# A change to a kernel

A Trainium2 kernel in raw Bass. Each change is traced through the code before it is run; then its result is given, and at the end why.

## The inputs

From the reference program:

~~~python
D_MODEL = 1024
BATCH = 1
SEQ = 256
DEPTH = 2
HEAD_DIM = 64
MOBA_HEADS = 8
MOBA_BLOCK = 256
MOBA_TOPK = 3
SB_HEADS = 8
MLA_HEADS = 8
MLA_Q_LORA = 256
MLA_KV_LORA = 128
MLA_NOPE = 64
MLA_ROPE = 32
MLA_V = 64
MLA_QK = MLA_NOPE + MLA_ROPE
ROPE_THETA = 500000.0
PARTIAL_ROT = HEAD_DIM // 4
Q_BLOCK = 128
D_FF = 2816
N_BRANCH = 3
BRANCH_W = 512
N_SUB = 3
EPS = 1e-6
MOBA_W = MOBA_HEADS * HEAD_DIM
SB_W = SB_HEADS * HEAD_DIM
SPLIT_1 = 3 * MOBA_W
SPLIT_2 = SPLIT_1 + 3 * SB_W
SPLIT_3 = SPLIT_2 + MLA_Q_LORA
SPLIT_4 = SPLIT_3 + MLA_KV_LORA
SPLIT_5 = SPLIT_4 + MLA_ROPE
N_IN = SPLIT_5 + N_BRANCH * D_MODEL
CHUNK = 64
N_MIXERS = 2
N_LAYERS_A = (DEPTH + 1) // 2
N_LAYERS_B = DEPTH // 2
A_HEADS = 8
A_HEAD_DIM = 64
A_V_DIM = 2 * A_HEAD_DIM
T5_BUCKETS = 32
T5_MAX_DIST = 1024
B_HEADS = 16
B_HEAD_DIM = D_MODEL // B_HEADS
LEFT_CHUNKS = 8
BAND = (LEFT_CHUNKS + 1) * CHUNK
MAX_REL = 256
N_EXPERTS = 16
N_GROUPS = 4
E_PER_GROUP = N_EXPERTS // N_GROUPS
TOPK_GROUPS = 1
def setup_inputs(seed=0):
    out = dict(first_inputs(seed))
    for name, value in second_inputs(seed + 1).items():
        if name != "x":
            out[name + "_2"] = value
    return out
def setup_inputs(seed=0):
    import zlib
    import numpy as np
    out = dict(_drawn_inputs(seed))
    spreads = {}
    factors = {'mla_q_norm': 3.23,
     'ada_b_2': 4.241,
     'norm_mix_g_2': 8.0,
     'norm_ffn_g_2': 3.979,
     't5_bias_2': 3.646,
     'a_q_gain_2': 8.0,
     'a_k_gain_2': 8.0,
     'a_lambda_2': 3.836,
     'a_subln_g_2': 8.0,
     'b_q_gain_2': 8.0,
     'b_k_gain_2': 8.0,
     'b_rel_bias_2': 8.0}
    for name, (base, spread) in spreads.items():
        noise = np.random.default_rng([zlib.crc32(name.encode()), seed]).standard_normal(out[name].shape)
        drawn = base * np.exp(spread * noise) if base else spread * noise
        out[name] = __import__('jax').numpy.asarray(drawn.astype(out[name].dtype))
    for name, factor in factors.items():
        out[name] = (out[name] * factor).astype(out[name].dtype)
    return out
~~~

## The kernel

This version passes the check below. Parts that the changes do not touch are left out, as marked.

~~~python
from contextlib import ExitStack
import math
import numpy as np
import concourse.bass as bass
from concourse import mybir
F32 = mybir.dt.float32
F32R = mybir.dt.float32r
ACT = mybir.ActivationFunctionType
ALU = mybir.AluOpType
AX = mybir.AxisListType.X
P = 128
S = 256
NT = S // P
D = 1024
KT = D // P
DEPTH = 2
FF = 2816
HD = 64
NH = 8
W_BR = NH * HD
QL, KVL, ROPE, NOPE = 256, 128, 32, 64
# ... lines 22 to 24 left out
EXP, EF = 16, 512
# ... lines 26 to 38 left out
PARTS = 3
HEAD_CHUNKS = 16
NVEC = DEPTH * 9 + DEPTH * 6
SLICES = 3
UC = 2 * SLICES
# ... lines 44 to 47 left out
NSUB = DEPTH * 3 + DEPTH * 2
FFN_BLOCKS = FF // BLK
MOE_BLOCKS = EXP * EF // BLK
PROJ_W = 6 * 512 + QL + KVL + ROPE
MQ, MK = 1536, 2304
BRANCHES = (2, 0, 1)
SLOT_HEADS = 3 * NH
# ... lines 55 to 66 left out
    blocks, of = [("J", 1)], []
# ... lines 68 to 77 left out
    at = {}
    def use(*what):
        at[what] = len(at)
# ... lines 81 to 96 left out
        self.which, self.slots, self.fills, self.late = which, slots, fills, late
        self.maps = 16 // slots
        self.turns = {s: [] for s in range(slots)}
        for s, name, half in ((q_turns, "qT", 1), (k_turns, "kT", 1), (y_turns, "yT", 0)):
# ... lines 101 to 115 left out
BAND = Heads("b", 16, {0: [(6, 0), (6, 1)], 1: [(7, 0), (7, 1)], 2: [(8, 0), (8, 1)], 3: [(9, 0), (9, 1)], 4: [(10, 0)],
                       5: [(10, 1)], 6: [(11, 0)], 7: [(11, 1)], 11: [(12, 0)], 12: [(12, 1)]}, 4, 6, 9, None)
# ... lines 118 to 156 left out
    at = dict.fromkeys(kinds, 0)
    plan = []
    for step in steps:
# ... lines 160 to 228 left out
def build(nc, wstream, ada_stream, c_in, xin, const_in, vec_in, bgate_in, lam_in, rbias_in, t5_in, rel_in, rw_in, out):
    plan = make_plan()
# ... lines 231 to 241 left out
    with ExitStack() as ctx:
        def sb(name, shape, dt=F32):
            return ctx.enter_context(nc.sbuf_tensor(name, shape, dt))
        def sem(name):
            return ctx.enter_context(nc.semaphore(name))
# ... lines 247 to 252 left out
        tok = sb("tok", [P, NT, D])
        hT_at = nc.sbuf_base
        hT_hi = sb("hT_hi", [P, KT, S], F32R)
        hT_lo = sb("hT_lo", [P, KT, S], F32R)
# ... lines 257 to 274 left out
        end_hi = yT_hi[:, 2:4, :].rearrange("p a s -> p (a s)")
        end_lo = yT_lo[:, 2:4, :].rearrange("p a s -> p (a s)")
        tf_at = nc.sbuf_base
        tf = sb("tf", [P, 2, 512])
# ... lines 279 to 290 left out
        both = pair[:].rearrange("p a t c -> p a (t c)")
# ... lines 292 to 294 left out
        mod = sb("mod", [P, NVEC, KT])
        pick = nc.alloc_sbuf_tensor_at("pick", [P, 2, NT, 4, SLOTS], F32R, offset=nc.sbuf_base)
        c_row = sb("c_row", [P, D])
        ss = sb("ss", [P, 64])
        rs = sb("rs", [P, 64])
# ... lines 300 to 307 left out
        rw_hi = sb("rw_hi", [P, KT * EXP], F32R)
        rw_lo = sb("rw_lo", [P, KT * EXP], F32R)
# ... lines 310 to 316 left out
        logit_exp = rt[0:EXP].rearrange("p a c -> p (a c)")
        acc = ctx.enter_context(nc.psum_tensor("acc", [P, 4, 512], F32))
        gu = ctx.enter_context(nc.psum_tensor("gu", [P, 2, 512], F32))
        tr = ctx.enter_context(nc.psum_tensor("tr", [P, 2, 512], F32))
# ... lines 321 to 326 left out
        pe_used = sem("pe_used")
        tr_full = sem("tr_full")
        tr_free = sem("tr_free")
        th_ready = sem("th_ready")
        tf_ready = sem("tf_ready")
        sg_ready = sem("sg_ready")
        hid_ready = sem("hid_ready")
        rs_req = sem("rs_req")
        rs_done = sem("rs_done")
        acc_read = sem("acc_read")
        hi_part = sem("hi_part")
        x_part = sem("x_part")
        src_ready = sem("src_ready")
# ... lines 340 to 345 stand in the diff
        p_ready = sem("p_ready")
# ... lines 347 to 366 left out
        dve_up = sem("dve_up")
# ... lines 368 to 371 left out
        slice_sum = sem("slice_sum")
        sq_ready = sem("sq_ready")
        ada_done = sem("ada_done")
# ... lines 375 to 392 left out
        gate_made = sem("gate_made")
# ... lines 394 to 412 left out
        split_norms = [k for k in range(1, NSUB) if k < 3 * DEPTH or (k - 3 * DEPTH) % 2 == 0]
# ... lines 414 to 418 left out
        def halves_done(k):
# ... lines 420 to 425 stand in the diff
# ... lines 426 to 567 left out
        def _(act):
# ... lines 569 to 573 left out
            def hi_half(n, h):
                if h == 0:
                    act.wait_ge(landed[slots[n][0]], 16 * (slots[n][1] + 1))
                    act.wait_ge(pe_used, n + 1)
                c = slice(h * D, (h + 1) * D)
                ins = act.activation(w_hi[:, n % PARTS, c], stage[:, n % STAGES, c], ACT.Copy)
                ins.then_inc(hi_ready if h else hi_part, 1)
# ... lines 581 to 597 left out
            def squares(b, srcs):
                for i, (src, width) in enumerate(srcs):
                    ins = act.activation(tok[:, i % 2, 0:width], src, ACT.Square, scale=width ** -0.5,
                                         accum_out=ss[:, i:i + 1])
                    if i < len(srcs) - 1:
                        own(ins)
                ins.then_inc(rs_req, 1)
            def mean_square(request, at, halves, parts=None, read=None, full=None):
                if request > 1:
                    act.wait_ge(rs_req, request - 1)
                for h in range(2):
                    if parts:
                        act.wait_ge(x_ready if h else x_part, parts)
                    if full:
                        act.wait_ge(half_done, full - 1 + h)
                    ins = act.activation(both[:, h, :], halves[h], ACT.Square, scale=D ** -0.5,
                                         accum_out=ss[:, at + 8 * h:at + 8 * h + 1])
                    if h == 0 and read is not None:
                        ins.then_inc(read, 1)
# ... lines 617 to 627 stand in the diff
                        act.wait_ge(tr_full, b["u"] + r + 1)
                        src = tr[:, (b["u"] + r) % 2, :]
                    else:
                        act.wait_ge(tf_ready, b["tf"] + r + 1)
# ... lines 632 to 634 left out
                    act.activation(d, src[:, 0:w], ACT.Copy).then_inc(th_ready, 1)
            def ffn(b, nb, k):
                peeled, turns = block_order(nb)
                n0, g0 = b["n"], b["hid"]
                if k == 2:
                    act.activation(rw_hi[:], rw[:], ACT.Copy).then_inc(rwhi_ready, 1)
                    act.wait_ge(lam_dot, 1)
                    act.activation(lam_s[:, 2:4], lam_s[:, 0:2], ACT.Exp).then_inc(lam_exp, 1)
                if k == 2:
                    act.dma_start(z_mix[:, 0, :], c_in[1].partition_broadcast(P)).then_inc(c_ld, 16)
                if k == 3:
                    act.wait_ge(c_ld, 32)
                    act.activation(z_mix[:, 1, :], z_mix[:, 0, :], ACT.Silu).then_inc(c_ready, 1)
                def silu(g, i=0):
                    act.wait_ge(pe_used, n_b(g) + 1 + PARTS + STAGES * i)
                    if not isinstance(i, int) or g >= 1:
                        act.wait_ge(hid_ready, g0 + g + 2 * i)
                    first = isinstance(i, int) and g == 0
                    src = acc[:, 0:NT, 0:BLK] if first else gu[:, :, 0:BLK]
                    act.activation(pair[:, 0], src, ACT.Silu).then_inc(sg_ready, 1)
                def n_b(g):
                    return n0 + 1 if g == 0 else n0 + 3 * g
                def turn_hi(g, u, i=0):
                    act.wait_ge(tr_full, u + 1 + 2 * i)
                    if not isinstance(i, int) or g >= 1:
                        act.wait_ge(pe_used, n0 + 3 * g + 1 + 1 + PARTS + STAGES * i)
                    act.activation(hid_hi, tr[:, u % 2, :], ACT.Copy).then_inc(th_ready, 1)
                def block_(g, i=0):
                    if not isinstance(i, int) or g > 1:
                        hi(n0 + 3 * g - 1, i)
                    silu(g - 1, i)
                    hi(n0 + 3 * g, i)
                    hi(n0 + 3 * g + 1, i)
                    turn_hi(g - 1, hidden_turn(b["u"], g - 1), i)
                for g in range(1, 1 + peeled):
                    block_(g)
                with act.Fori(0, turns) as i:
                    block_(1 + peeled, i)
                    block_(2 + peeled, i)
                hi(n0 + 3 * nb - 1)
                silu(nb - 1)
                act.wait_ge(tr_full, hidden_turn(b["u"], nb - 1) + 1)
                act.wait_ge(pe_used, n0 + 1 + PARTS)
                act.activation(end_hi, tr[:, hidden_turn(b["u"], nb - 1) % 2, :], ACT.Copy).then_inc(th_ready, 1)
                ahead(n0 + 3 * nb)
# ... lines 680 to 936 left out
            def mixer(b, l):
# ... lines 938 to 1048 left out
                sigmoid(FILL_BLOCK[SLOT_HEADS - 3])
# ... lines 1050 to 1060 stand in the diff
            for t in range(NT):
                by_root(plan[0][1], 0, t)
            hi(0)
            for at, (step, b) in enumerate(plan):
                kind = step[0]
                if kind == "norm":
                    k = step[1]
# ... lines 1068 to 1077 stand in the diff
                        mean_square(norm_request(b, k, 1), 1, row_halves(1), NT * (k - 1) + 2)
# ... lines 1079 to 1096 stand in the diff
                    high(2)
                    if chunks:
                        hi(b["n"] + 2)
                    high(3)
                elif kind == "ffn" and not step[3]:
                    ffn(b, step[2], step[1])
                elif kind == "ffn":
                    l = (step[1] - 3 * DEPTH) // 2
                    act.wait_ge(count_ready, l + 1)
                    most = act.value_load(fullest_i[0:1, 0:1], min_val=0, max_val=S)
                    with act.If(most <= SLOTS):
                        moe(b, l)
# ... lines 1109 to 1115 stand in the diff
                    mixer(b, step[1])
                elif kind == "backT":
                    take_hi(b, 4, hT_hi, True)
                elif kind == "out":
                    for c in range(2, 4):
                        hi(b["n"] + c)
# ... lines 1122 to 1128 stand in the diff
                        act.activation((h_hi, h_lo)[part][:, t, half * 512:(half + 1) * 512], h_banks[j % 6],
                                       ACT.Copy).then_inc(h_ready, 1)
        @block.vector
        def _(dve):
            ups = 0
            turn, per_turn = 0, 0
            def own(ins):
                nonlocal ups
                ups += 1
                ins.then_inc(dve_up, 1)
                dve.wait_ge(dve_up, ups + per_turn * turn)
# ... lines 1140 to 1151 left out
            def lo_half(n, h, parts):
                dve.wait_ge(hi_ready, n + 1) if h else dve.wait_ge(hi_part, parts)
                c = slice(h * D, (h + 1) * D)
                ins = dve.tensor_tensor(w_lo[:, n % PARTS, c], stage[:, n % STAGES, c],
                                        w_hi[:, n % PARTS, c].bitcast(F32), ALU.subtract)
                if h:
                    ins.then_inc(chunk_ready, 1)
            def flat(ap):
                return ap.rearrange("p a b -> p (a b)")
            def take_lo(b, rounds, dst_hi, dst_lo, cols=None, width=(512, 512, 512, 512)):
                def rest(r):
                    dve.wait_ge(th_ready, b["th"] + r + 1)
                    w = width[r]
                    src = tf[:, (b["tf"] + r) % 2, 0:w] if cols else tr[:, (b["u"] + r) % 2, 0:w]
                    dve.tensor_tensor(flat(dst_lo[:, 2 * r:2 * r + w // S, :]), src,
                                      flat(dst_hi[:, 2 * r:2 * r + w // S, :]).bitcast(F32),
                                      ALU.subtract).then_inc(tr_free, 1)
# ... lines 1169 to 1175 left out
                            ins = dve.tensor_scalar(tf[:, (b["tf"] + r) % 2, a * S:(a + 1) * S],
                                                    tr[:, (b["u"] + r) % 2, a * S:(a + 1) * S], c0, c1, ALU.mult, op1)
# ... lines 1178 to 1196 left out
            def ada_bias(at, width, i=0):
# ... lines 1198 to 1201 left out
                else:
                    dst, bias = mod_flat[:, bass.ds(at + 2 * UC * i, width)], vec[:, bass.ds(base + 2 * UC * i, width)]
# ... lines 1204 to 1223 left out
            def late_gate():
# ... lines 1225 to 1229 left out
                dve.nop().then_inc(gate_made, 1)
            def factors(k):
                scale, gate = mods[:, k, 1, :], mods[:, k, 2, :]
# ... lines 1233 to 1235 left out
                ins = dve.scalar_tensor_tensor(scale, scale, 1.0, gain("pre"), ALU.add, ALU.mult)
                if 0 < k < 6:
                    own(dve.scalar_tensor_tensor(gate, gate, 1.0, gain("post"), ALU.add, ALU.mult))
                    if k % 3 != 1:
# ... lines 1240 to 1247 stand in the diff
                sg, hid = pair[:, 0], pair[:, 1]
# ... lines 1249 to 1253 left out
                def turn_lo(g, i=0, to=(hid_hi, hid_lo)):
                    dve.wait_ge(th_ready, th0 + g + 1 + 2 * i)
# ... lines 1256 to 1639 left out
            def mixer(b, l):
# ... lines 1641 to 1810 left out
                for s_ in range(SLOT_HEADS, len(MIX_FILL)):
# ... lines 1812 to 1817 stand in the diff
                if t == 0:
                    dve.wait_ge(gate_in, 16 * (k + 1))
                for h in range(2):
                    c = slice(512 * h, 512 * h + 512)
                    if k < 6:
                        dve.wait_ge(rs_req, resid_request(b, t)) if h else dve.wait_ge(acc_read, NT * k + t + 1)
                    elif t == 0:
                        dve.wait_ge(half_done, halves_done(k))
                    elif k % 2:
                        dve.wait_ge(whole_done, (k - 3 * DEPTH) // 2 + 1)
                    else:
                        dve.wait_ge(pe_used, b["n"] + PARTS)
                    dve.tensor_tensor(gated[:, c], acc[:, 2 * t + h, :], tok[:, 0, c], ALU.mult).then_inc(dve_up, 1)
                ups += 2
                if k < 6:
                    dve.wait_ge(rs_done, resid_request(b, t))
                if after:
                    dve.wait_ge(rs_done, norm_request(after, k + 1, 0))
                for h in range(2):
                    c = slice(512 * h, 512 * h + 512)
                    dve.wait_ge(dve_up, ups - 1 + h)
# ... lines 1839 to 1843 left out
                    ins.then_inc(x_ready if h else x_part, 1)
            factors(0)
            for at, (step, b) in enumerate(plan):
                kind = step[0]
                if kind == "norm":
                    k = step[1]
                    def scaled(r):
# ... lines 1851 to 1866 stand in the diff
                        dve.wait_ge(chunk_ready, b["n"])
                        dve.wait_ge(rs_done, norm_request(b, k, 0))
                        next_low(b["n"], 1)
# ... lines 1870 to 1877 stand in the diff
                    if k == 0 or not chunks:
                        if k == 0:
                            lo(0)
                        rest(0)
                        scaled(1)
                        scaled(2)
                        rest(1)
# ... lines 1885 to 1890 stand in the diff
                        scaled(1)
                        dve.wait_ge(rs_done, norm_request(b, k, 1))
                        lo_half(b["n"] + 1, 1, 0)
                        rest(1)
# ... lines 1895 to 1975 left out
        def _(pe):
            def mm3(dst, l_hi, l_lo, r_hi, r_lo, start, stop, signal=None):
                ins = pe.matmul(dst, l_hi, r_hi, start=start, stop=False, skip_group_check=True)
                if signal is not None:
                    ins.then_inc(signal, 1)
                pe.matmul(dst, l_hi, r_lo, start=False, stop=False, skip_group_check=True)
# ... lines 1982 to 2014 stand in the diff
                                            w_hi[:, s, k * 512:k * 512 + width], start=False, stop=r % 2 == 1 and k == 3,
# ... lines 2016 to 2023 stand in the diff
                s = n % PARTS
# ... lines 2025 to 2031 left out
                if t:
                    ins.then_inc(pe_used, 1)
            def last_rows(n, t, lhs):
                s = n % PARTS
                for h in range(2):
                    for k in range(2):
# ... lines 2038 to 2045 stand in the diff
                for k in ks:
                    l_hi, l_lo = lhs(k, t)
                    for h in range(2):
                        c = slice(k * D + h * 512, k * D + (h + 1) * 512)
                        ins = mm3(acc[:, 2 * t + h, :], l_hi, l_lo, w_hi[:, s, c], w_lo[:, s, c], False, last and k == 1)
                return ins
# ... lines 2052 to 2080 left out
            def low_rows(n, lhs):
# ... lines 2082 to 2088 left out
                ins.then_inc(pe_used, 1)
            def turn(u, srcs, i=0, per=0, scaled=None):
                if scaled is None:
                    pe.wait_ge(tr_free, u + 1 + per * i)
                else:
                    pe.wait_ge(tf_ready, scaled)
                for j, src in enumerate(srcs):
# ... lines 2096 to 2102 stand in the diff
                    first = isinstance(i, int) and g == 0
# ... lines 2104 to 2114 left out
                def block_(g, i=0):
                    up(n0 + 3 * g - 1, 0, g, i)
                    turn_hidden(g - 1, i)
# ... lines 2118 to 2124 stand in the diff
                for g in range(1, 1 + peeled):
# ... lines 2126 to 2134 left out
                def of(hi_part, lo_part):
                    return lambda k, t: tuple(v[:, (2 * k + t) * P:(2 * k + t + 1) * P] for v in (hi_part, lo_part))
                prev, last = n0 + 3 * g + 1, n0 + 3 * g + 2
# ... lines 2138 to 2141 left out
                row_part(prev, 0, (1,), of(hid_hi, hid_lo), False)
                pe.wait_ge(tr_free, hidden_turn(b["u"], g) + 1 + 2)
# ... lines 2144 to 2150 stand in the diff
                def bank(what):
# ... lines 2152 to 2263 left out
            def moe_dense(b):
# ... lines 2265 to 2286 left out
                def down(p, i, last):
                    pe.wait_ge(tr_free, u0 + 4 * p + 3 + 1 + 2 + 4 * i)
                    for h in range(2):
# ... lines 2290 to 2292 left out
                        for e in range(2):
                            for t in range(NT):
# ... lines 2295 to 2299 left out
                                if last and h == 1 and e == 1 and t == 0:
                                    ins.then_inc(half_done, 1)
                    ins.then_inc(whole_done if last else chunk_ready, 1 if last else PER_PAIR)
# ... lines 2303 to 2308 left out
                pe.nop().then_inc(pe_used, 3 * MOE_BLOCKS)
                for p in range(PAIRS):
                    expert_pair(p, last=p == PAIRS - 1)
                pe.wait_ge(whole_done, moe_first.index(n0) + 1)
# ... lines 2313 to 2319 stand in the diff
                    return b["u"] + hd.tr_at[what]
                def copied(*what):
                    pe.wait_ge(tr_free, u_of(*what) + 1 + 2)
                def half(c, t, dst, k0, first, last, ks=range(4)):
# ... lines 2324 to 2326 left out
                    for k in ks:
                        cols = slice(k * 512, (k + 1) * 512)
# ... lines 2329 to 2331 left out
                def take_turn(name, half, r):
                    at = 512 * half + 2 * r * P + (1024 if name == "kT" else 0)
                    if name == "yT":
                        if hd.which == "a":
                            pe.wait_ge(src_ready, b["src"] + 5 + half)
# ... lines 2337 to 2376 left out
                def out(s_):
# ... lines 2378 to 2385 left out
                        pe.wait_ge(fill_out[1], f0 + 3)
# ... lines 2387 to 2393 stand in the diff
                columns(n0 + 4, lambda t: acc[:, t, :], 0, 4, True, False)
# ... lines 2395 to 2418 left out
                last = hd.slots - 1
                out(last)
                pe.wait_ge(o_free, b["ov"] + last)
# ... lines 2422 to 2424 left out
                half(13, 1, acc[:, 2, :], 0, True, False).then_inc(pe_used, 1)
# ... lines 2426 to 2428 left out
                half(14, 0, acc[:, 1, :], 4, False, True, range(2, 4)).then_inc(half_used, 1)
# ... lines 2430 to 2436 stand in the diff
                def copied(*what):
                    pe.wait_ge(tr_free, u_of(*what) + 1 + 2)
                def part(c, t, dst, k0, ks, first, last):
# ... lines 2440 to 2442 left out
                    for k in ks:
                        cols = slice(k * 512, (k + 1) * 512)
# ... lines 2445 to 2480 left out
                def out(s_):
# ... lines 2482 to 2488 left out
# ... lines 2489 to 2495 stand in the diff
                columns(n0 + 4, lambda t: acc[:, t, :], 0, 4, True, False)
# ... lines 2497 to 2555 left out
                part(13, 1, acc[:, 2, :], 0, range(2, 4), False, False).then_inc(pe_used, 1)
# ... lines 2557 to 2561 left out
                chunk_wait(n0 + 15)
# ... lines 2563 to 2569 stand in the diff
                    return b["u"] + MIX_TR[what]
                def copied(*what):
                    pe.wait_ge(tr_free, u_of(*what) + 1 + 2)
                def half(c, t, dst, k0, first, last, src=(hT_hi, hT_lo)):
# ... lines 2574 to 2576 left out
                    for k in range(4):
                        cols = slice(k * 512, (k + 1) * 512)
                        ins = mm3(dst, *(v[:, k0 + k, t * P:(t + 1) * P] for v in src), w_hi[:, n % PARTS, cols],
                                  w_lo[:, n % PARTS, cols], first and k == 0, last and k == 3)
                    ins.then_inc(pe_used if t else half_used, 1)
                def up_q(t, pair_):
                    n = n0 + 4
                    for o, w in ((0, 512), (512, 256)):
                        for k in range(2):
                            cols = slice(k * 768 + o, k * 768 + o + w)
                            ins = mm3(pair_[:, o // 512, 0:w], yT_hi[:, k, t * P:(t + 1) * P], yT_lo[:, k, t * P:(t + 1) * P],
                                      w_hi[:, n % PARTS, cols], w_lo[:, n % PARTS, cols], k == 0, k == 1)
                    ins.then_inc(pe_used if t else half_used, 1)
                def up_kv(t, pair_):
                    n = n0 + 5
                    for h in range(2):
                        cols = slice(h * 512, h * 512 + 512)
                        ins = mm3(pair_[:, h, :], yT_hi[:, 2, t * P:(t + 1) * P], yT_lo[:, 2, t * P:(t + 1) * P],
                                  w_hi[:, n % PARTS, cols], w_lo[:, n % PARTS, cols], True, True)
                    ins.then_inc(pe_used if t else half_used, 1)
                def m_turns(r0):
# ... lines 2598 to 2604 stand in the diff
                turn(u_of("cT", 1), [proj[:, t, c0 + QL:c0 + QL + P] for t in range(NT)])
# ... lines 2606 to 2725 left out
                last = SLOT_HEADS - 1
# ... lines 2727 to 2735 left out
            pe.nop().then_inc(pe_used, PARTS)
            pe.wait_ge(ld, 16 * N_LD)
# ... lines 2738 to 2747 stand in the diff
                    most = pe.value_load(fullest_i[0:1, 0:1], min_val=0, max_val=S)
                    with pe.If(most <= SLOTS):
                        moe(b, l)
                    with pe.Else():
                        moe_dense(b)
# ... lines 2753 to 2761 stand in the diff
                        turn(b["u"] + r, merged(r))
                    last_fill()
                elif kind == "out":
                    def of(c):
                        return lambda k, t: tuple(v[:, 2 * c + k, t * P:(t + 1) * P] for v in (hT_hi, hT_lo))
# ... lines 2767 to 2773 left out
                    rows(b["n"] + 1, of(1), False, False)
                    for t in range(NT):
                        for c in range(2, 4):
# ... lines 2777 to 2786 stand in the diff
                    pe.wait_ge(rw_ready, 1)
                    for t in range(NT):
                        for k in range(KT):
# ... lines 2790 to 2796 stand in the diff
                    for t in range(NT):
                        ins = pe.transpose(tr[:, b["u"] % 2, t * EXP:(t + 1) * EXP], logit_exp[:, t * P:(t + 1) * P],
                                           ident[0:EXP, 0:EXP])
# ... lines 2800 to 2852 left out
    at = 0
    def tiles(m, kt, width):
        return m.reshape(kt, P, width).transpose(1, 0, 2)
    def add(block, pitch=None):
        nonlocal at
        kt, width = block.shape[1], block.shape[2]
# ... lines 2859 to 2861 left out
    def ffn(blocks):
        held = None
        for g, u, d in blocks:
            for half in range(2):
                r = slice(512 * half, 512 * half + 512)
                add(np.concatenate([tiles(g[r], 4, BLK), tiles(u[r], 4, BLK)], 2))
            if held is not None:
                add(held)
            held = tiles(d, 2, D)
        add(held)
# ... lines 2872 to 2874 left out
    def col_blocks(m, width=512):
        for half in range(2):
# ... lines 2877 to 2880 left out
        def columns(c, part, width=512):
            add(tiles(w_in[512 * part:512 * part + 512, c:c + width], 4, width), 512)
        for part in range(2):
            columns(3072, part, PROJ_W - 3072)
        for part in range(2):
# ... lines 2886 to 2888 left out
        for part in range(2):
# ... lines 2890 to 2902 left out
    for l, which in enumerate("ab"):
# ... lines 2904 to 2928 left out
        cols = np.concatenate([np.asarray(p).reshape(-1, P).T for p in parts], 1)
# ... lines 2930 to 2936 left out
    for name, src in (("a_q", "a_q_gain_2"), ("a_k", "a_k_gain_2"), ("b_q", "b_q_gain_2"), ("b_k", "b_k_gain_2")):
# ... lines 2938 to 2960 left out
~~~

## The check

Each version is built for the chip and then run in the instruction-level simulator with its race detector on. The run must end, and the outputs must be finite and agree with the reference within bounds. A version can fail by a data race, a semaphore race, a deadlock, NaN or inf, wrong values, a read of memory that it has not written, or a refusal by the build. The simulator fills memory that was never written with NaN and refuses most reads of bytes that still belong to an earlier tile. The race detector takes semaphore waits and drains, with what follows from them, as order. Queue order serves between TensorE's matmuls and transposes, except in the row-tile case below; on another engine it does not order a compute instruction's write after an earlier compute instruction's read, whatever the distance. It also counts as data races, when nothing orders them, two engines on one PSUM bank and 32-partition quadrant, reads included; two matmuls from different row tiles of one tiling mode into one bank and quadrant; and two Pool instructions in which different Q7 cores both read or both write the same 16 partitions, the cores being counted from each operand's start partition. A wait on an engine's compute instruction covers its earlier compute instructions. Most reads of SBUF or PSUM bytes last written under another tensor's name are refused, padding included.

## Change 1, to the kernel above

~~~diff
--- before.py
+++ after.py
@@ -340,6 +340,12 @@
         x_ready = sem("x_ready")
         whole_done = sem("whole_done")
         half_done = sem("half_done")
+        last_half = sem("last_half")
+        row_read = sem("row_read")
+        turn_half = sem("turn_half")
+        pair_read = sem("pair_read")
+        hi_two = sem("hi_two")
+        first_mod = sem("first_mod")
         s_full = sem("s_full")
         s_free = sem("s_free")
         m_ready = sem("m_ready")
@@ -420,6 +426,8 @@
             return 2 * min(k + 1, 3 * DEPTH) + max(0, k + 1 - 3 * DEPTH)
         def norm_request(b, k, t):
             return b["req"] - NT + 2 * t + 2 if 1 <= k <= 6 else b["req"] + t + 1
+        def turned_pair(r):
+            return gu if r % 2 else tr
         def resid_request(b, t):
             return b["req"] + 2 * t + 1
         ident, ones, tri = cst("ident"), cst("ones"), cst("tri")
@@ -617,11 +625,16 @@
                 ins.then_inc(rs_req, 1)
             def row_halves(t):
                 return [x[:, t, 512 * h:512 * h + 512] for h in range(2)]
-            def gated_square(b, k, t):
-                if t:
-                    act.wait_ge(pe_used, b["n"] + PARTS)
-                mean_square(resid_request(b, t), NT + t, [acc[:, 2 * t + h, :] for h in range(2)], read=acc_read,
-                            full=None if t else halves_done(k))
+            def gated_square(b, k):
+                mean_square(resid_request(b, 0), NT, [acc[:, h, :] for h in range(2)], read=acc_read, full=halves_done(k))
+            def second_square(b, k):
+                act.wait_ge(rs_req, resid_request(b, 1) - 1)
+                act.wait_ge(pe_used, b["n"] + PARTS)
+                act.activation(both[:, 1, :], acc[:, 3, :], ACT.Square, scale=D ** -0.5,
+                               accum_out=ss[:, NT + 9:NT + 10]).then_inc(acc_read, 1)
+                act.wait_ge(row_read, k + 1)
+                act.activation(both[:, 0, :], acc[:, 2, :], ACT.Square, scale=D ** -0.5,
+                               accum_out=ss[:, NT + 1:NT + 2]).then_inc(rs_req, 1)
             def take_hi(b, rounds, dst, plain, width=512):
                 for r in range(rounds):
                     if plain:
@@ -1050,11 +1063,13 @@
                 sigmoid(FILL_BLOCK[SLOT_HEADS - 1])
                 hi(n0 + MIX_CHUNKS)
                 hi(n0 + MIX_CHUNKS + 1)
+            def half_by_root(b, k, t, half):
+                act.wait_ge(rs_done, norm_request(b, k, t))
+                c = slice(512 * half, 512 * half + 512)
+                act.activation(tok[:, 1 - t, c], x[:, t, c], ACT.Copy, scale=rs[:, t:t + 1]).then_inc(src_ready, 1)
             def by_root(b, k, t):
-                act.wait_ge(rs_done, norm_request(b, k, t))
                 for half in range(2):
-                    c = slice(512 * half, 512 * half + 512)
-                    act.activation(tok[:, 1 - t, c], x[:, t, c], ACT.Copy, scale=rs[:, t:t + 1]).then_inc(src_ready, 1)
+                    half_by_root(b, k, t, half)
             act.wait_ge(ld, 16 * N_LD)
             for t in range(NT):
                 mean_square(norm_request(plan[0][1], 0, t), t, row_halves(t))
@@ -1068,10 +1083,14 @@
                     chunks = k < 3 * DEPTH or (k - 3 * DEPTH) % 2 == 0
                     def high(r):
                         t, half = r // 2, r % 2
-                        act.wait_ge(tf_ready, b["tf"] + r + 1)
-                        act.activation(hT_hi[:, 4 * half:4 * half + 4, t * P:(t + 1) * P],
-                                       tf[:, (b["tf"] + r) % 2, :].rearrange("p (c s) -> p c s", c=4),
-                                       ACT.Copy).then_inc(th_ready, 1)
+                        for two in range(2):
+                            act.wait_ge(pair_read if two else turn_half, 4 * k + r + 1)
+                            for j in range(2):
+                                c = 4 * half + 2 * two + j
+                                ins = act.activation(hT_hi[:, c, t * P:(t + 1) * P],
+                                                     turned_pair(r)[:, two, j * P:(j + 1) * P], ACT.Identity,
+                                                     scale=mod[:, 3 * k + 1, c:c + 1], bias=mod[:, 3 * k, c:c + 1])
+                            ins.then_inc(th_ready if two else hi_two, 1)
                     if k and not chunks:
                         mean_square(norm_request(b, k, 0), 0, row_halves(0), NT * (k - 1) + 1)
                         by_root(b, k, 0)
@@ -1079,18 +1098,28 @@
                         high(0)
                         by_root(b, k, 1)
                         high(1)
+                    elif k and k <= 6:
+                        mean_square(norm_request(b, k, 0), 0, row_halves(0), NT * (k - 1) + 1)
+                        hi_half(b["n"] + 1, 0)
+                        half_by_root(b, k, 0, 0)
+                        second_square(plan[at - 1][1], k - 1)
+                        high(0)
+                        half_by_root(b, k, 0, 1)
+                        hi_half(b["n"] + 1, 1)
+                        mean_square(norm_request(b, k, 1), 1, row_halves(1), NT * (k - 1) + 2)
+                        high(1)
+                        by_root(b, k, 1)
                     elif k:
                         mean_square(norm_request(b, k, 0), 0, row_halves(0), NT * (k - 1) + 1)
                         hi_half(b["n"] + 1, 0)
                         by_root(b, k, 0)
-                        if k <= 6:
-                            gated_square(plan[at - 1][1], k - 1, 1)
                         high(0)
                         hi_half(b["n"] + 1, 1)
                         mean_square(norm_request(b, k, 1), 1, row_halves(1), NT * (k - 1) + 2)
                         high(1)
                         by_root(b, k, 1)
                     else:
+                        act.wait_ge(first_mod, 1)
                         high(0)
                         hi(1)
                         high(1)
@@ -1109,7 +1138,7 @@
                     with act.Else():
                         moe_dense(b)
                 elif kind == "resid" and step[1] < 6:
-                    gated_square(b, step[1], 0)
+                    gated_square(b, step[1])
                 elif kind == "heads":
                     two_maps(b) if step[1] == "a" else heads(b, BAND)
                 elif kind == "mixer":
@@ -1122,7 +1151,7 @@
                     ahead(b["n"] + 4)
                 elif kind == "route":
                     act.wait_ge(logits_made, step[1] + 1)
-                    act.activation(logit_exp, gu[0:EXP, 1, 0:S], ACT.Exp, scale=-1.0).then_inc(th_ready, 1)
+                    act.activation(logit_exp, acc[0:EXP, 3, 0:S], ACT.Exp, scale=-1.0).then_inc(th_ready, 1)
                     for j in range(8):
                         act.wait_ge(h_full, 8 * step[1] + j + 1)
                         part, t, half = j // 4, j // 2 % 2, j % 2
@@ -1240,8 +1269,7 @@
                         own(dve.tensor_scalar(gate, gate, 0.5, None, ALU.mult))
                 else:
                     own(ins)
-                if k:
-                    dve.nop().then_inc(gate_made, 1)
+                dve.nop().then_inc(gate_made if k else first_mod, 1)
             def ffn(b, k, nb):
                 peeled, turns = block_order(nb)
                 n0, g0, th0 = b["n"], b["hid"], b["th"]
@@ -1812,6 +1840,23 @@
                     for t in range(NT):
                         take_block(s_, t)
                     lo(n0 + MIX_CHUNKS + s_ - SLOT_HEADS)
+            def second_gated(k, b, h):
+                nonlocal ups
+                c = slice(512 * h, 512 * h + 512)
+                if h:
+                    dve.wait_ge(acc_read, NT * k + 2)
+                    ups += 1
+                else:
+                    dve.wait_ge(last_half, k + 1)
+                dve.tensor_tensor(tok[:, 0, c], acc[:, 2 + h, :], tok[:, 0, c],
+                                  ALU.mult).then_inc(dve_up if h else row_read, 1)
+            def second_sum(k, b):
+                dve.wait_ge(rs_done, resid_request(b, 1))
+                for h in range(2):
+                    c = slice(512 * h, 512 * h + 512)
+                    dve.wait_ge(dve_up, ups) if h else dve.wait_ge(row_read, k + 1)
+                    dve.scalar_tensor_tensor(x[:, 1, c], tok[:, 0, c], rs[:, NT + 1:NT + 2], x[:, 1, c],
+                                             ALU.mult, ALU.add).then_inc(x_ready if h else x_part, 1)
             def residual(k, b, t, after=None):
                 nonlocal ups
                 gated, row = tok[:, 1 - t, :], x[:, t, :]
@@ -1851,16 +1896,21 @@
                         dve.wait_ge(tr_full, b["u"] + r + 1)
                         if r >= 2:
                             dve.wait_ge(tr_free, b["u"] + r + 1)
-                        for j in range(4):
-                            c = 4 * (r % 2) + j
-                            ins = dve.tensor_scalar(tf[:, (b["tf"] + r) % 2, j * P:(j + 1) * P],
-                                                    tr[:, (b["u"] + r) % 2, j * P:(j + 1) * P],
-                                                    mod[:, 3 * k + 1, c:c + 1], mod[:, 3 * k, c:c + 1], ALU.mult, ALU.add)
-                        ins.then_inc(tf_ready, 1)
+                        for two in (1, 0):
+                            if two == 0:
+                                dve.wait_ge(hi_two, 4 * k + r + 1)
+                            for j in range(2):
+                                c, at = 4 * (r % 2) + 2 * two + j, (2 * two + j) * P
+                                ins = dve.tensor_scalar(tf[:, (b["tf"] + r) % 2, at:at + P],
+                                                        turned_pair(r)[:, two, j * P:(j + 1) * P],
+                                                        mod[:, 3 * k + 1, c:c + 1], mod[:, 3 * k, c:c + 1],
+                                                        ALU.mult, ALU.add)
+                            ins.then_inc(pair_read if two else tf_ready, 1)
                     def rest(r):
                         t, half = r // 2, r % 2
                         at = (slice(None), slice(4 * half, 4 * half + 4), slice(t * P, (t + 1) * P))
                         dve.wait_ge(th_ready, b["th"] + r + 1)
+                        dve.wait_ge(tf_ready, b["tf"] + r + 1)
                         dve.tensor_tensor(hT_lo[at], tf[:, (b["tf"] + r) % 2, :].rearrange("p (c s) -> p c s", c=4),
                                           hT_hi[at].bitcast(F32), ALU.subtract).then_inc(tr_free, 1)
                     if k == 3 * DEPTH + 2:
@@ -1870,8 +1920,10 @@
                         dve.wait_ge(next_lo, 2)
                         dve.nop().then_inc(chunk_ready, 1)
                     chunks = k < 3 * DEPTH or (k - 3 * DEPTH) % 2 == 0
-                    if k and chunks and k < 3 * DEPTH + 2:
+                    if k and chunks and k <= 6:
+                        second_gated(k - 1, plan[at - 1][1], 0)
                         lo_half(b["n"] + 1, 0, split_norms.index(k) + 1)
+                        second_gated(k - 1, plan[at - 1][1], 1)
                     scaled(0)
                     if k == 3 * DEPTH + 2:
                         lo_half(b["n"] + 1, 0, split_norms.index(k) + 1)
@@ -1885,6 +1937,14 @@
                         rest(2)
                         if k == 0:
                             lo(b["n"] + 1)
+                    elif k <= 6:
+                        rest(0)
+                        second_sum(k - 1, plan[at - 1][1])
+                        lo_half(b["n"] + 1, 1, 0)
+                        scaled(1)
+                        rest(1)
+                        scaled(2)
+                        rest(2)
                     else:
                         residual(k - 1, plan[at - 1][1], 1)
                         rest(0)
@@ -1982,33 +2042,45 @@
                 return pe.matmul(dst, l_lo, r_hi, start=False, stop=stop, skip_group_check=True)
             def chunk_wait(n, i=0, rounds=1):
                 pe.wait_ge(chunk_ready, n + 1 + STAGES * rounds * i)
-            def norm_round(u, tf0, r, src0):
+            def norm_round(b, r):
                 t, half = r // 2, r % 2
-                pe.wait_ge(src_ready, src0 + r + 1)
-                pe.wait_ge(tf_ready, tf0 + r - 1) if r >= 2 else pe.wait_ge(tr_free, u + r + 1)
+                pe.wait_ge(src_ready, b["src"] + r + 1)
+                if r >= 2:
+                    pe.wait_ge(tf_ready, b["tf"] + r - 1)
+                    pe.wait_ge(th_ready, b["th"] + r - 1)
+                elif r == 0:
+                    pe.wait_ge(tr_free, b["u"] + 2)
                 for j in range(4):
                     c = 4 * half + j
-                    ins = pe.transpose(tr[:, (u + r) % 2, j * P:(j + 1) * P], tok[:, 1 - t, c * P:(c + 1) * P], ident)
+                    ins = pe.transpose(turned_pair(r)[:, j // 2, j % 2 * P:(j % 2 + 1) * P],
+                                       tok[:, 1 - t, c * P:(c + 1) * P], ident)
+                    if j == 1:
+                        ins.then_inc(turn_half, 1)
                 ins.then_inc(tr_full, 1)
             def normed(b, part):
                 def ready(t):
                     if part == 0 and t == 1:
-                        norm_round(b["u"] - 4, b["tf"] - 4, 3, b["src"] - 4)
+                        norm_round(plan[0][1], 3)
                     pe.wait_ge(tr_free, b["u"] - 1 + part + 2 * t)
                 return ready
-            def first_columns(b, dst, width=512):
+            def first_columns(k_norm, norm, b, dst, width=512):
                 for t in range(NT):
                     for part in range(2):
                         r, n = 2 * t + part, b["n"] + part
                         s = n % PARTS
                         if t == 0:
                             chunk_wait(n)
-                        pe.wait_ge(th_ready, b["th"] - 3 + r)
                         for k in range(4):
+                            if k == 0:
+                                pe.wait_ge(hi_two, 4 * k_norm + r + 1)
+                            elif k == 2:
+                                pe.wait_ge(th_ready, b["th"] - 3 + r)
                             lhs = hT_hi[:, 4 * part + k, t * P:(t + 1) * P]
                             for w in (w_hi, w_lo):
                                 pe.matmul(dst(t), lhs, w[:, s, k * 512:k * 512 + width], start=r % 2 == 0 and k == 0 and w is w_hi,
                                           stop=False, skip_group_check=True)
+                        if r < 3:
+                            norm_round(norm, r + 1)
                         pe.wait_ge(tr_free, b["u"] - 1 + r)
                         for k in range(4):
                             ins = pe.matmul(dst(t), hT_lo[:, 4 * part + k, t * P:(t + 1) * P],
@@ -2016,8 +2088,6 @@
                                             skip_group_check=True)
                         if t:
                             ins.then_inc(pe_used, 1)
-                        if t == 0:
-                            norm_round(b["u"] - 4, b["tf"] - 4, 2 + part, b["src"] - 4)
             def columns(n, dst, k0, kts, first, last, width=512, src=(hT_hi, hT_lo), i=0, pitch=512, ready=None,
                         only=range(NT)):
                 chunk_wait(n, i)
@@ -2038,8 +2108,8 @@
                         l_hi, l_lo = lhs(k, t)
                         c = slice(k * D + h * 512, k * D + (h + 1) * 512)
                         ins = mm3(acc[:, 2 * t + h, :], l_hi, l_lo, w_hi[:, s, c], w_lo[:, s, c], False, k == 1)
-                    if t == 0:
-                        ins.then_inc(half_done, 1)
+                    if t == 0 or h == 0:
+                        ins.then_inc(last_half if t else half_done, 1)
                 return ins
             def row_part(n, t, ks, lhs, last):
                 s = n % PARTS
@@ -2096,7 +2166,7 @@
                     rows_ = src.shape[-1]
                     ins = pe.transpose(tr[0:rows_, u % 2, j * P:(j + 1) * P], src, ident)
                 ins.then_inc(tr_full, 1)
-            def ffn(b, nb, k=None):
+            def ffn(norm, b, nb, k):
                 peeled, turns = block_order(nb)
                 n0, g0 = b["n"], b["hid"]
                 def up(n, half, g, i=0, ready=None):
@@ -2118,7 +2188,7 @@
                     up(n0 + 3 * g, 1, g, i)
                     down(n0 + 3 * g + 1, g - 1, isinstance(i, int) and g == 1, False, i)
                 if k:
-                    first_columns(b, lambda t: acc[:, t, :])
+                    first_columns(k, norm, b, lambda t: acc[:, t, :])
                 else:
                     for half in range(2):
                         up(n0 + half, half, 0, ready=normed(b, half))
@@ -2144,7 +2214,7 @@
                 chunk_wait(last)
                 last_rows(last, 0, of(end_hi, end_lo))
                 row_part(prev, 1, (0, 1), of(hid_hi, hid_lo), False).then_inc(pe_used, 1)
-                row_part(last, 1, (0, 1), of(end_hi, end_lo), True).then_inc(pe_used, 1)
+                last_rows(last, 1, of(end_hi, end_lo)).then_inc(pe_used, 1)
             def moe(b, l):
                 n0 = b["n"]
                 u0 = b["u"]
@@ -2313,7 +2383,7 @@
                 pe.nop().then_inc(chunk_ready, PER_PAIR)
             def small_mm(dst, lhs, rhs, start=True, stop=True):
                 return pe.matmul(dst, lhs, rhs, start=start, stop=stop, skip_group_check=True)
-            def heads(b, hd):
+            def heads(norm, b, hd):
                 n0, f0, per = b["n"], b["fo"], hd.maps
                 width = HD * per
                 def u_of(*what):
@@ -2387,7 +2457,7 @@
                     small_mm(o[:, 0:width], pT[:, 0:128], proj[:, 0, at:at + width])
                     small_mm(o[:, P:P + width], pT[:, 128:256], proj[:, 0, at:at + width], True, False)
                     small_mm(o[:, P:P + width], pT[:, 256:384], proj[:, 1, at:at + width], False, True).then_inc(o_full, 1)
-                first_columns(b, lambda t: acc[:, t, :])
+                first_columns(3 * DEPTH + 2, norm, b, lambda t: acc[:, t, :])
                 for part in range(2):
                     columns(n0 + 2 + part, lambda t: acc[:, 2 + t, :], 4 * part, 4, part == 0, part == 1)
                 pe.wait_ge(pre_out, b["po"] + 1)
@@ -2430,7 +2500,7 @@
                 half(15, 0, acc[:, 0, :], 4, False, True).then_inc(half_done, 1)
                 half(14, 1, acc[:, 3, :], 4, False, True).then_inc(pe_used, 1)
                 half(15, 1, acc[:, 2, :], 4, False, True).then_inc(pe_used, 1)
-            def two_maps(b):
+            def two_maps(norm, b):
                 n0, f0 = b["n"], b["fo"]
                 def u_of(*what):
                     return b["u"] + MAP_TR[what]
@@ -2489,7 +2559,7 @@
                     small_mm(o[:, 0:P], pT[:, 0:128], proj[:, 0, at:at + P])
                     small_mm(o[:, P:2 * P], pT[:, 128:256], proj[:, 0, at:at + P], True, False)
                     small_mm(o[:, P:2 * P], pT[:, 256:384], proj[:, 1, at:at + P], False, True).then_inc(o_full, 1)
-                first_columns(b, lambda t: acc[:, t, :])
+                first_columns(3 * DEPTH, norm, b, lambda t: acc[:, t, :])
                 for c in range(2):
                     columns(n0 + 2 + c, lambda t: acc[:, 2 + t, :], 4 * c, 4, c == 0, c == 1)
                 pe.wait_ge(pre_out, b["po"] + 1)
@@ -2563,7 +2633,7 @@
                 part(15, 0, acc[:, 0, :], 4, range(2, 4), False, True).then_inc(half_done, 1)
                 part(14, 1, acc[:, 3, :], 4, range(2, 4), False, True).then_inc(pe_used, 1)
                 part(15, 1, acc[:, 2, :], 4, range(4), False, True).then_inc(pe_used, 1)
-            def mixer(b, l):
+            def mixer(norm, b, l):
                 n0, f0, o0 = b["n"], b["fo"], b["ov"]
                 c0 = 6 * 512
                 def u_of(*what):
@@ -2598,7 +2668,7 @@
                     for r in range(r0, r0 + 2):
                         at = (MQ if r < 4 else MK) + QK_C * 2 * (r % 4)
                         turn(u_of("mT", r), [proj[:, t, at + QK_C * j:at + QK_C * (j + 1)] for j in range(2) for t in range(NT)])
-                first_columns(b, lambda t: acc[:, t, 0:PROJ_W - c0], PROJ_W - c0)
+                first_columns(3 * l + 1, norm, b, lambda t: acc[:, t, 0:PROJ_W - c0], PROJ_W - c0)
                 columns(n0 + 2, lambda t: acc[:, 2 + t, :], 0, 4, True, False)
                 pe.wait_ge(src_ready, b["src"] + 1)
                 turn(u_of("cT", 0), [proj[:, t, c0 + k * P:c0 + (k + 1) * P] for k in range(2) for t in range(NT)])
@@ -2738,10 +2808,11 @@
             for step, b in plan:
                 kind = step[0]
                 if kind == "norm":
-                    for r in range(3 if step[1] == 0 else 2 if step[1] < 3 * DEPTH or (step[1] - 3 * DEPTH) % 2 == 0 else 4):
-                        norm_round(b["u"], b["tf"], r, b["src"])
+                    norm = b
+                    for r in range(3 if step[1] == 0 else 1 if step[1] in split_norms else 4):
+                        norm_round(norm, r)
                 elif kind == "ffn" and not step[3]:
-                    ffn(b, step[2], step[1])
+                    ffn(norm, b, step[2], step[1])
                 elif kind == "ffn":
                     l = (step[1] - 3 * DEPTH) // 2
                     pe.wait_ge(count_ready, l + 1)
@@ -2753,9 +2824,9 @@
                         pe.wait_ge(tr_full, b["u"] + MOE_BLOCKS)
                         pe.nop().then_inc(tr_full, MOE_TURNS - MOE_BLOCKS)
                 elif kind == "heads":
-                    two_maps(b) if step[1] == "a" else heads(b, BAND)
+                    two_maps(norm, b) if step[1] == "a" else heads(norm, b, BAND)
                 elif kind == "mixer":
-                    last_fill = mixer(b, step[1])
+                    last_fill = mixer(norm, b, step[1])
                 elif kind == "backT":
                     pe.wait_ge(mg_ready, b["mg"] - 2)
                     for r in range(2):
@@ -2777,10 +2848,10 @@
                             if t == 0:
                                 pe.wait_ge(tr_free, b["u"] + c - 1)
                                 chunk_wait(b["n"] + c)
-                            if t == 0 and c == 3:
-                                last_rows(b["n"] + c, t, of(c))
-                                continue
-                            ins = row_part(b["n"] + c, t, (0, 1), of(c), c == 3)
+                            if c == 3:
+                                ins = last_rows(b["n"] + c, t, of(c))
+                            else:
+                                ins = row_part(b["n"] + c, t, (0, 1), of(c), False)
                             if t:
                                 ins.then_inc(pe_used, 1)
                 elif kind == "route":
@@ -2790,7 +2861,7 @@
                             if k % 4 == 0:
                                 pe.wait_ge(tr_free, b["u"] - 4 + 2 * t + k // 4 + 1 + 2)
                             e, cols = slice(k * EXP, (k + 1) * EXP), slice(t * P, (t + 1) * P)
-                            ins = mm3(gu[0:EXP, 1, cols], rw_hi[:, e], rw_lo[:, e], hT_hi[:, k, cols], hT_lo[:, k, cols],
+                            ins = mm3(acc[0:EXP, 3, cols], rw_hi[:, e], rw_lo[:, e], hT_hi[:, k, cols], hT_lo[:, k, cols],
                                       k == 0, k == KT - 1)
                     ins.then_inc(logits_made, 1)
                     pe.wait_ge(th_ready, b["th"] + 1)
~~~

### Trace

1. Hunks in order.
- Six semaphores are added, plus `turned_pair(r)`: `tr` for even r, `gu` for odd r.
- ACT: `gated_square` keeps row 0 only; `second_square` reads acc bank 3, then bank 2.
- ACT: `by_root` is split by half; `high` reads PSUM with scale and bias from `mod`. The branch order for k 1..6 changes, k=0 waits on `first_mod`, and route reads acc bank 3.
- DVE: the `factors` nop changes; `second_gated` and `second_sum` are added; `scaled` reads `turned_pair`; `rest` also waits on `tf_ready`.
- PE: `norm_round`, `first_columns`, `last_rows`, the ffn and out tails, the call signatures and the logits bank change.

2. Are two engines ever on one bank within a norm round? PE puts j=0,1 in bank 0 and signals `turn_half`, then puts j=2,3 in bank 1 and signals `tr_full`. ACT reads bank 0 after `turn_half` and signals `hi_two`. DVE reads bank 1 first, after `tr_full`, and signals `pair_read`. ACT takes bank 1 after `pair_read`; DVE takes bank 0 after `hi_two`. Each bank has one user at a time, and `first_columns` meanwhile writes acc banks 0 and 1.

3. Reuse by round r+2: r=2 waits `tf_ready` tf+1 (both DVE reads of round 0) and `th_ready` th+1 (ACT's two=1 part, with its earlier one). r=3 waits tf+2 and th+2. Round 0 waits `tr_free` u+2, which frees both tr banks. Round 1 writes `gu` with no `tr_free` or `tf_ready` wait of its own. Is an older `gu` reader still open? Round 0 waited on `src_ready` from ACT, which covers ACT's earlier reads; ACT had waited on `x_part`/`x_ready` from DVE, which cover DVE's older reads. Pool has no PSUM access. At k=0 nothing has used `gu`.

4. After the norm, a turn at index b.u waits `tr_free` b.u+1. With the offset of 2 this means round 2 is released. Round 3 sits in `gu`, so tr is free. For `gu`, the last `first_columns` wait is b.u-1+3, which is `rest(3)`; that itself waited for `th_ready` and `tf_ready`. Closed.

5. Counts 4*k+r+1: every norm k=0..9 runs four rounds. Split norms (1..6, 8) issue one up front and three from `first_columns` (`if r < 3`); k=0 issues three plus round 3 in `normed`; 7 and 9 issue four. `first_columns` receives 3l+1 (1, 4), 6, 8, or the ffn's k. For r=0, k=2 it waits `th_ready` b.th-3, equal to norm.th+1. All agree.

6. Last rows. `last_rows(t=1)` gives `last_half` after h=0 (bank 2) while PE goes on to bank 3; h=1 carries only `pe_used`. For t=0 both h still signal `half_done`. In "out", the t=0 result of `last_rows` gets no further increment. One `last_half` comes per k=0..5, from four ffn steps and two out steps, matching k+1.

7. Row 1 readers. DVE h=0 reads bank 2 after `last_half` while ACT reads bank 3 after `pe_used`. DVE h=1 reads bank 3 after `acc_read` 2k+2; ACT reads bank 2 after `row_read` k+1. `acc_read` gets one from row 0's square and one here, so 2k+2 is exact. No bank is shared.

8. Is the in-place write of `tok[:, 0, c]` safe against row 0's reads of the gate? Row 0's multiplies signal `dve_up`, and `residual` waits for both before its sums. `by_root` for row 1 overwrites `tok[:, 0]` only after `mean_square` saw `x_ready`, given by `second_sum`. Row 0's halves go to `tok[:, 1]`, whose DVE read is covered by the earlier `x_ready`.

9. Requests with residual base R: R+1, norm row 0 at R+2, residual row 1 at R+3, norm row 1 at R+4. `second_square` waits R+2, ordering its writes to `both` after the previous squares; it raises R+3 on its last instruction. The ss columns are 11 and 3, the same as NT+1 and NT+1+8. `dve_up` gains one with `ups += 1`, and `second_sum` waits that value.

10. Can k=1 lock? ACT: square, `hi_half`, half root, `second_square`, `high(0)`. DVE: gated h=0 (needs PE only), `lo_half` (ACT already past it), gated h=1 (ACT's first square), `scaled(0)` (PE round 0). PE then needs `hi_two`, then `th_ready`, and issues round 1, whose `src_ready` comes from the second half root. DVE: `rest(0)`, `second_sum`, `lo_half` h=1, `scaled(1)`. ACT issues `hi_half` h=1 before the square that needs `x_ready`. Round 2 needs row 1's root, issued after `high(1)`; `rest(1)`, `scaled(2)`, `rest(2)` follow. Round 3 needs the second half of that root, and rounds 1 and 2 progress. No cycle.

11. k=8: one round up front; DVE does `scaled(0)`, `residual`, `rest(0)`, `scaled(1)`. PE issues round 1 after chunk n's high products, before waiting on chunk n+1. `high(1)` needs `x_ready`, already given. k=0 issues `scaled(2)` before `rest(1)`; its tf slot is released by `rest(0)`. Both run through.

12. Values and operands: ACT Identity takes [P,1] scale and bias and writes F32R to SBUF, a legal form. The Trainium skill's ScalarE page gives one fused rounding, so hi may differ slightly from rounding DVE's value. The low part is tf minus the actual hi, so the sum is restored.

13. Who orders `mod` for ACT? At k=0 `first_mod` follows an `own` wait. For k>0 ACT has `x_part`/`x_ready` from DVE's residual, which cover factors issued earlier; the calls of `factors(k)` are in left-out lines. Old hT readers: PE's are covered by `turn_half`, DVE's by the x semaphores.

14. Route: acc bank 3 was last read in row 1's residual, ahead of `src_ready`. Logits come after all four rounds; PE waits `th_ready` th+1 before it goes on, so the exp read is closed. Keeping them in `gu` would have met round 3's readers, which the move avoids.

15. The riskiest new access is ACT's direct read of `turned_pair` with `mod`; the banks are closed by `turn_half`, `pair_read` and `hi_two`, and `mod` by `first_mod` or the x semaphores as far as printed. No fault was found, so a pass is forecast, with the unprinted `factors` calls as the remaining doubt.

Verdict before the run: it passes the check (chance of passing: 77 in 100).

### Result

The version passed the check. It also gave the right result on a Trainium2 chip.

## Why change 1 passed

A near version failed with a data race:

~~~text
RaceCondition: Single-core race (core 0)
READ(mod) without proper synchronization with prior op WRITE(mod) which is DVE instruction #17, but this READ is only synchronized with DVE instructions through #10.
Prior Instruction I-3881 : DVE TensorTensor wait:S[slice_sum]>=8 out=[dt.float32@mod_set:[[240, 128], [1, 16]]] in=[dt.float32@mod_set:[[240, 128], [1, 16]], dt.float32@vec_set:[[379, 128], [1, 16]]] op=AluOpType.add  update:S[ada_done]++1
[cut]
~~~

From that version to this one:

~~~diff
--- before.py
+++ after.py
@@ -346,4 +346,5 @@
         pair_read = sem("pair_read")
         hi_two = sem("hi_two")
+        first_mod = sem("first_mod")
         s_full = sem("s_full")
         s_free = sem("s_free")
@@ -1119,4 +1120,5 @@
                         by_root(b, k, 1)
                     else:
+                        act.wait_ge(first_mod, 1)
                         high(0)
                         hi(1)
@@ -1268,6 +1270,5 @@
                 else:
                     own(ins)
-                if k:
-                    dve.nop().then_inc(gate_made, 1)
+                dve.nop().then_inc(gate_made if k else first_mod, 1)
             def ffn(b, k, nb):
                 peeled, turns = block_order(nb)
~~~

The easiest place to break was the new ACT read in `high`. It takes `scale=mod[:, 3 * k + 1, c:c + 1]` and `bias=mod[:, 3 * k, c:c + 1]`, where before only DVE read `mod` for this step, behind its own earlier writes.

For k = 0, ACT's squares and roots do not depend on DVE's `mod` writes. PE's `turn_half` shows only that the transposes landed. The near version lacked `act.wait_ge(first_mod, 1)`. Its message names a READ of `mod` against DVE instruction #17, an add that updates `ada_done`, while the reader is covered only through #10. The reader is cut from the message; it is likely the first `high(0)`.

Here `factors(0)` ends with `own(ins)`, which waits for the scale write, and then `dve.nop().then_inc(gate_made if k else first_mod, 1)`. The check's rule that a wait on an engine's compute instruction covers its earlier compute instructions brings in the ada adds, shift included, through the `own` wait. For k of 1 and more, `x_part` and `x_ready` come from later DVE work.

The banks hold too. ACT takes bank 0 after `turn_half`, DVE takes bank 1 after `tr_full`, and they swap through `hi_two` and `pair_read`. This meets the PSUM page's rule on one bank and quadrant.

The trace in hindsight. Step 13 decided it: `first_mod` follows the `own` wait at k = 0, and the x semaphores serve later norms. The near version's message confirms that this was the exposed read. Recounted: seven split norms (1 to 6 and 8), four rounds per norm, six `last_half` increments for k 0 to 5, and `acc_read` 2k+2 all agree with the code.

Step 3's "At k=0 nothing has used `gu`" rested on left-out lines, as did step 13's placing of the later `factors` calls, which it said. The pass leaves no race reported at either place on the simulated run, and the chip's right result agrees.

To carry over. When an operation that reads a table moves to another engine, check its first use separately: the old engine's waits on its own writes do not serve the new reader, and semaphores that cover later rounds may not exist yet in the first.
